# A change to a kernel

A Trainium2 kernel in raw Bass. Each change is traced through the code before it is run; then its result is given, and at the end why.

## The inputs

From the reference program:

~~~python
D_MODEL = 1024
BATCH = 1
SEQ = 256
DEPTH = 2
N_EVEN = (DEPTH + 1) // 2
N_ODD = DEPTH // 2
D_A = D_MODEL // 2
A_CONV = 3
D_B = D_MODEL // 2
POOL_WINDOWS = (2, 4, 8, 16)
POOL_GROUPS = len(POOL_WINDOWS)
POOL_GC = D_B // POOL_GROUPS
EV_IN = 3 * D_A + D_B
EV_MIX = D_A + D_B
D_C = D_MODEL // 2
HEAD_DIM = 64
H_C = D_C // HEAD_DIM
Q_BLOCK = 128
D_D = D_MODEL // 2
D_CONV = 31
OD_IN = 3 * D_C + H_C + 2 * D_D
OD_MIX = D_C + D_D
D_FF = int(math.ceil((8 * D_MODEL / 3) / 256) * 256)
ALPHA = (2.0 * DEPTH) ** 0.25
BETA = (8.0 * DEPTH) ** -0.25
LN_EPS = 1e-5
ATTN_HEADS = 8
ATTN_WIDTH = ATTN_HEADS * HEAD_DIM
GLA_HEADS = 4
GLA_DK = 64
GLA_DV = 128
GLA_K_WIDTH = GLA_HEADS * GLA_DK
GLA_V_WIDTH = GLA_HEADS * GLA_DV
GLA_GATE_RANK = 16
GLA_TAU = 16.0
GLA_CHUNK = 64
MIX_WIDTH = ATTN_WIDTH + GLA_V_WIDTH
IN_WIDTH = 3 * ATTN_WIDTH + 2 * GLA_K_WIDTH + 2 * GLA_V_WIDTH + GLA_GATE_RANK
D_FF_2 = -(-8 * D_MODEL // (3 * 256)) * 256
ROPE_THETA = 500000.0
def setup_inputs(seed=0):
    out = dict(first_inputs(seed))
    for name, value in second_inputs(seed + 1).items():
        if name != "x":
            out[name + "_2"] = value
    return out
def setup_inputs(seed=0):
    import zlib
    import numpy as np
    out = dict(_drawn_inputs(seed))
    spreads = {}
    factors = {'od_cn_b': 3.993}
    for name, (base, spread) in spreads.items():
        noise = np.random.default_rng([zlib.crc32(name.encode()), seed]).standard_normal(out[name].shape)
        drawn = base * np.exp(spread * noise) if base else spread * noise
        out[name] = __import__('jax').numpy.asarray(drawn.astype(out[name].dtype))
    for name, factor in factors.items():
        out[name] = (out[name] * factor).astype(out[name].dtype)
    return out
~~~

## The kernel

This version passes the check below. Parts that the changes do not touch are left out, as marked.

~~~python
from contextlib import ExitStack
import concourse.bass as bass
from concourse import mybir
ALU = mybir.AluOpType
ACT = mybir.ActivationFunctionType
AX_X = mybir.AxisListType.X
F32 = mybir.dt.float32
F32R = mybir.dt.float32r
I32 = mybir.dt.int32
P = 128
D = 1024
SEQ = 256
NT = SEQ // P
# ... lines 14 to 28 left out
TAPS = 31
# ... lines 30 to 43 left out
OD_COLS = (1544, 2056, 0, 512, 1024)
HY_COLS = (1536, 0, 512, 2048, 2560, 1024)
COLS = (EV_COLS, OD_COLS, HY_COLS, HY_COLS)
OD_F = 1536
HY_LOW = 3072
GATES = 8
TINY = {1: (0, GATES), 2: (GATES, RANK), 3: (GATES + RANK, RANK)}
TINY_W = GATES + 2 * RANK
LEVELS = (128, 64, 32, 16, 8, 4, 2, 1)
C_IDENT = 0
C_ONE = C_IDENT + P
C_CAUSAL = C_ONE + 1
C_DIL = C_CAUSAL + P
C_COS = C_DIL + 3 * P
C_SIN = C_COS + NT * ROPE_HALF
C_LEVEL = C_SIN + NT * ROPE_HALF
C_POOL = C_LEVEL + (len(LEVELS) - 1) * P
C_EYE = C_POOL + len(WINDOWS) * PAD
N_CONST = C_EYE + 32
R_EVCONV, R_PSCALE, R_DW, R_DWB, R_CNG, R_CNB, R_GLAB = 0, 3, 4, 35, 36, 37, 38
N_ROWS = 39
PROW = 16 * 7
PARAMS = 16 * 9
# ... lines 67 to 72 stand in the diff
    c = np.zeros((P, N_CONST), np.float32)
    i = np.arange(P)
    c[:, C_IDENT:C_IDENT + P] = np.eye(P)
    c[:, C_ONE] = 1.0
    c[:, C_CAUSAL:C_CAUSAL + P] = np.where(i[:, None] >= i[None, :], 0.0, -MASKED)
    def dilated(dist):
        n = sum(((dist >= 0) & (dist <= w) & (dist % d == 0)).astype(np.int64) for w, d in DILATED)
        return np.where(n > 0, -np.log(np.maximum(n, 1)), -MASKED)
    near = i[:, None] - i[None, :]
    c[:, C_DIL:C_DIL + P] = dilated(near)
    c[:, C_DIL + P:C_DIL + 2 * P] = dilated(near + P)
    c[:, C_DIL + 2 * P:C_DIL + 3 * P] = dilated(near)
    inv = np.float32(ROPE_THETA) ** (-(np.arange(ROPE_HALF, dtype=np.float32) * 2.0) / np.float32(2 * ROPE_HALF))
    ang = np.arange(SEQ, dtype=np.float32)[:, None] * inv.astype(np.float32)[None, :]
    for t in range(NT):
        c[:, C_COS + ROPE_HALF * t:C_COS + ROPE_HALF * (t + 1)] = np.cos(ang[P * t:P * (t + 1)])
        c[:, C_SIN + ROPE_HALF * t:C_SIN + ROPE_HALF * (t + 1)] = np.sin(ang[P * t:P * (t + 1)])
    for n, m in enumerate(LEVELS[1:]):
        blk = i // (2 * m)
        right = i // m % 2
        c[:, C_LEVEL + P * n:C_LEVEL + P * (n + 1)] = (
            (blk[:, None] == blk[None, :]) & (right[:, None] == 0) & (right[None, :] == 1))
    for g, w in enumerate(WINDOWS):
# ... lines 96 to 98 left out
def tap_quads(taps):
    import numpy as np
    quads = np.zeros((4 * QUADS, HALF), np.float32)
    quads[:TAPS] = taps
# ... lines 103 to 106 left out
        self.sem, self.per, self.layers = sem, per, layers
    def at(self, layer, i):
        return self.layers.index(layer) * self.per + i + 1
class Chain:
    def __init__(self, eng, sem):
        self.eng, self.sem, self.n = eng, sem, 0
    def step(self, ins):
        self.n += 1
        ins.then_inc(self.sem, 1)
        return self.n
    def settle(self, n=None):
        self.eng.wait_ge(self.sem, self.n if n is None else n)
# ... lines 119 to 124 left out
def blocks_kernel(nc, a, out):
    ctx = ExitStack()
    with ctx:
        top = [1280]
        def place(name, shape, dt, at=None):
            size = 4
            for n in shape[1:]:
                size *= n
            if at is None:
                at = top[0]
                top[0] += (size + 31) // 32 * 32
            return nc.alloc_sbuf_tensor_at(name, list(shape), dt, offset=at), at
        w_hi, _ = place("w_hi", [P, N_W, 2 * CH], F32R)
        w_lo, at_wl = place("w_lo", [P, N_W, 2 * CH], F32R)
        raw, _ = place("raw", [P, N_W, 2 * CH], F32, at_wl)
        x, _ = place("x", [P, NT, D], F32)
        a_hi, at_a = place("a_hi", [P, KD, SEQ], F32R)
        a_lo, _ = place("a_lo", [P, KD, SEQ], F32R)
        h_hi, at_h = place("h_hi", [P, KF, SEQ], F32R)
        h_lo, at_hl = place("h_lo", [P, KF, SEQ], F32R)
        rows, at_rows = place("rows", [P, 3, D], F32)
        nbuf, _ = place("nbuf", [P, D], F32)
        const, _ = place("const", [P, N_CONST], F32)
        pcol, _ = place("pcol", [P, 4, N_ROWS], F32)
        w_up, _ = place("w_up", [2 * RANK, 2, SEQ], F32)
        tiny_hi, _ = place("tiny_hi", [P, KD, GATES], F32R)
        tiny_lo, _ = place("tiny_lo", [P, KD, GATES], F32R)
        low_w, _ = place("low_w", [P, KD, 2, 2, RANK], F32R)
        fbias, _ = place("fbias", [GATES, 1], F32)
        quads, _ = place("quads", [P, 2, QUADS, 4], F32)
        stat, _ = place("stat", [P, 160], F32)
        silu, at_s = place("silu", [P, 2, NT, FC], F32)
# ... lines 157 to 162 stand in the diff
        squares, _ = place("squares", [P, D], F32, at_s)
        Y_LO = KF - KD
        at_m = at_h + KD * SEQ * 4
        def scratch(name, shape, slot):
            return place(name, shape, F32, int(at_m + 4096 * slot))[0]
        def late(name, shape, byte):
            return place(name, shape, F32, at_a + byte)[0]
        p_qk = scratch("p_qk", [P, NT, D], 0)
        qT, _ = place("qT", [P, 4, SEQ], F32, at_hl + Y_LO * SEQ * 4)
        kT, _ = place("kT", [P, 4, SEQ], F32, at_h)
        p_v = scratch("p_v", [P, NT, CH], 2)
        y_tok = scratch("y_tok", [P, NT, CH], 6)
        N_PROBS = 4
        probs = late("probs", [P, N_PROBS, 3 * P], 0)
        probsT = late("probsT", [P, 2, 3 * P], 6144)
        o_bias, _ = place("o_bias", [P, HEADS, 3 * P], F32, at_rows + 4 * D)
        cum_rows = nc.dram_tensor("cum_rows", (GATES, SEQ), F32, kind="Internal").ap()
        e_pc = scratch("e_pc", [P, NT, CH], 0)
        e_cT = scratch("e_cT", [P, 4, SEQ], 0)
        e_pv = scratch("e_pv", [P, NT, CH], 1)
        e_m = scratch("e_m", [P, 4, SEQ], 1)
        e_pu = scratch("e_pu", [P, NT, CH], 2)
        e_pb = scratch("e_pb", [P, NT, CH], 3)
# ... lines 186 to 189 left out
        e_u, _ = place("e_u", [P, 4, PAD + SEQ], F32, at_h)
        e_sA, _ = place("e_sA", [P, 4, PAD + SEQ], F32, at_hl + Y_LO * SEQ * 4)
        e_edge, _ = place("e_edge", [P, 4, PAD], F32, at_hl + (Y_LO + 5) * SEQ * 4)
        PADT = TAPS - 1
# ... lines 194 to 197 left out
        o_pad = scratch("o_pad", [P, 2, PADT + SEQ], 4.125)
# ... lines 199 to 201 left out
        o_acc = (*(scratch(f"o_acc{b}", [P, SEQ], 6.5 + b / 4) for b in range(2)),
# ... lines 203 to 207 left out
        o_f, _ = place("o_f", [GATES, 4, SEQ], F32, at_s)
# ... lines 209 to 213 left out
        g_z, _ = place("g_z", [P, 2, SEQ], F32, at_s)
        g_e, _ = place("g_e", [P, 2, SEQ], F32, at_s + 2048)
        g_b, _ = place("g_b", [P, 2, SEQ], F32, at_s + 4096)
        g_lowT, _ = place("g_lowT", [2 * RANK, SEQ], F32, at_s + 6400)
        g_x = scratch("g_x", [P, 2, 2, SEQ], 6)
        g_att, _ = place("g_att", [P, 2 * GLA_H, P], F32, at_h + 4 * SEQ * 4)
        g_far, _ = place("g_far", [P, GLA_H, P], F32, at_hl + (Y_LO + 4) * SEQ * 4)
# ... lines 221 to 264 left out
        def sem(name):
            return ctx.enter_context(nc.semaphore(name))
        every = list(range(len(LAYERS)))
        attn = [1, 2, 3]
        hyb = [2, 3]
        def stage(name, per, layers=None):
            return Stage(sem(name), per, every if layers is None else layers)
# ... lines 272 to 277 left out
        acc_done, last_half = sem("acc_done"), sem("last_half")
        a_out = sem("a_out")
        silu_done, glu_done = sem("silu_done"), sem("glu_done")
        h_turned, h_high, h_low = stage("h_turned", NC), stage("h_high", NC), stage("h_low", NC)
        bounds = list(range(NB))
        x_turned, x_high, x_low = (stage(n, 4, bounds) for n in ("x_turned", "x_high", "x_low"))
        acc_read = stage("acc_read", NT, bounds)
        spread = stage("spread", NT, [k for k in bounds if is_ln[k]])
        half_squared, half_gained, squared = (
            stage(n, NT, [k for k in bounds if not is_ln[k]]) for n in ("half_squared", "half_gained", "squared"))
        scaled = stage("scaled", NT, bounds)
        spread2 = stage("spread2", NT, [k for k in bounds if pre[k]])
        scaled2 = stage("scaled2", NT, [k for k in bounds if pre[k]])
        x_sum = stage("x_sum", NT, [k for k in bounds if pre[k]])
        x_ready = stage("x_ready", 2 * NT, bounds)
        act_step, dve_step, pool_step = sem("act_step"), sem("dve_step"), sem("pool_step")
        set_up, tiny_high, params_turned, params_out = sem("set_up"), sem("tiny_high"), sem("params_turned"), sem("params_out")
        tiny_done = sem("tiny_done")
        e_turned, e_act, e_dve = stage("e_turned", 10, [0]), stage("e_act", 4, [0]), stage("e_dve", 4, [0])
        e_pooled, e_high, e_low = stage("e_pooled", 1, [0]), stage("e_high", 6, [0]), stage("e_low", 6, [0])
        o_gated, o_turned, o_padded = stage("o_gated", 3, [1]), stage("o_turned", 3, [1]), stage("o_padded", 1, [1])
        o_fsum, o_fbiased, o_fcum = (stage(n, 1, [1]) for n in ("o_fsum", "o_fbiased", "o_fcum"))
        o_soft = stage("o_soft", 1, [1])
# ... lines 301 to 309 stand in the diff
        logits, lows, weighed = stage("logits", HEADS, attn), stage("lows", HEADS, attn), stage("weighed", HEADS, attn)
        p_turned, attended = stage("p_turned", HEADS, attn), stage("attended", HEADS, attn)
        tile_attended = stage("tile_attended", 1, attn)
        p_even, p_odd_a, p_odd_v = stage("p_even", HEADS // 2, attn), stage("p_odd_a", HEADS // 2, [1]), stage("p_odd_v", HEADS // 2, hyb)
        shared = stage("shared", NT, attn)
        a_spread, a_scaled, a_normed = (stage(n, NT, hyb) for n in ("a_spread", "a_scaled", "a_normed"))
        y_turned, y_high, y_low = stage("y_turned", 4, attn), stage("y_high", 4, attn), stage("y_low", 4, attn)
        l_sum, l_out, z_done, z_out, z_log = (stage(n, 1, hyb) for n in ("l_sum", "l_out", "z_done", "z_out", "z_log"))
        gqk_turned, gqk_out = stage("gqk_turned", 2, hyb), stage("gqk_out", 2, hyb)
        NL = len(LEVELS)
        g_diff, g_exp, g_scaled = (stage(n, NL, hyb) for n in ("g_diff", "g_exp", "g_scaled"))
        g_pair, g_kept = stage("g_pair", NL + 1, hyb), stage("g_kept", NL + 1, hyb)
        g_done, g_spread, g_rooted, g_normed = (stage(n, NT, hyb) for n in ("g_done", "g_spread", "g_rooted", "g_normed"))
        def w_in(l):
            return a["ev_w_in"][0] if l == 0 else a["od_w_in"][0] if l == 1 else a["w_in_2"][l - 2]
        def w_out(l):
            return a["ev_w_out"][0] if l == 0 else a["od_w_out"][0] if l == 1 else a["w_out_2"][l - 2]
        def w_ffn(l):
            if l < 2:
                both = a["ffn_w_in"][l].rearrange("(k p) (h c n) -> h p k c n", p=P, h=2, n=FC)
                return both[0], both[1]
            return tuple(a[n][l - 2].rearrange("(k p) (c n) -> p k c n", p=P, n=FC) for n in ("w_gate_2", "w_up_2"))
        def w_down(l):
# ... lines 333 to 386 left out
        prow_rows = (
            (R_EVCONV, a["ev_conv_w"][0]), (R_PSCALE, a["ev_pool_scale"]), (R_DW, a["od_dw_w"][0]), (R_DWB, a["od_dw_b"]),
# ... lines 389 to 391 left out
        def _(sp):
# ... lines 393 to 421 left out
            for l in every:
                win = w_in(l).rearrange("(k p) n -> k p n", p=P)
                for c, col in enumerate(COLS[l]):
                    for q in range(4):
# ... lines 426 to 430 left out
                        if (l, c, q) == (0, 0, 3):
                            for row, src in prow_rows:
                                sp.dma_start(prow[row:row + src.shape[0], :], src).then_inc(prow_in, 16)
# ... lines 434 to 452 left out
        def _(pe):
# ... lines 454 to 665 left out
                out_units(0, range(1, KD), 1)
            def odd_hook(c, q):
                if (c, q) == (0, 2):
                    tiny(1, 2, o_fsum)
                if (c, q) == (2, 0):
                    pe.wait_ge(o_gated.sem, o_gated.at(1, 0))
                    turn_blocks(0, o_d1, 0, o_turned)
                if (c, q) == (2, 1):
                    pe.wait_ge(o_gated.sem, o_gated.at(1, 1))
                    pe.wait_ge(o_fbiased.sem, o_fbiased.at(1, 0))
                    turn_quads(2, 0)
                if (c, q) == (2, 3):
                    pe.wait_ge(o_gated.sem, o_gated.at(1, 2))
                    pe.wait_ge(o_padded.sem, o_padded.at(1, 0))
                    turn_quads(0, 1)
                if (c, q) == (3, 2):
                    pe.wait_ge(o_fbiased.sem, o_fbiased.at(1, 0))
                    pe.wait_ge(a_out, out_at(1, 2, 1))
                    turn_qk(1, 0)
                if (c, q) == (4, 1):
                    pe.wait_ge(a_out, out_at(1, 3, 1))
                    pe.wait_ge(q_out.sem, q_out.at(1, 1))
                    turn_qk(1, 1)
# ... lines 689 to 694 stand in the diff
                turn_conv(1)
                pe.wait_ge(y_low.sem, y_low.at(1, 0))
                out_units(1, range(3), 0)
                pe.wait_ge(y_low.sem, y_low.at(1, 1))
                for t in range(NT):
                    pe.wait_ge(o_normed.sem, o_normed.at(1, t))
                    turn_tile(y_part(1, 2 + t)[2], o_z[:, t, :], y_turned)
                out_units(1, range(3, 4), 0)
                pe.wait_ge(shared.sem, shared.at(1, 1))
                out_units(1, range(1), 1)
                pe.wait_ge(y_low.sem, y_low.at(1, 2))
                out_units(1, range(4, KD), 0)
                out_units(1, range(1, 4), 1)
                pe.wait_ge(y_low.sem, y_low.at(1, 3))
                out_units(1, range(4, KD), 1)
            def turn_conv(t):
                for b in range(4):
                    tr = nc.tensor.transpose(tb[:, 2 + t, P * b:P * (b + 1)], o_acc[b][:, P * t:P * (t + 1)], ident)
                tr.then_inc(o_back.sem, 1)
            def hyb_hook(l):
                def hook(c, q):
                    if (c, q) == (0, 2):
                        low_rank(l, 0, l_sum)
# ... lines 718 to 832 left out
            def turn_quads(bank, i):
# ... lines 834 to 837 left out
                tr.then_inc(o_turned.sem, 1)
# ... lines 839 to 850 left out
            def attention(l):
                pe.wait_ge(q_out.sem, q_out.at(l, 1))
                pe.wait_ge(k_out.sem, k_out.at(l, 1))
                pair_logits(l, 0)
                pe.wait_ge(a_out, out_at(l, NA[l] - 1, 1))
                tap_quads_of(range(FIRST_QUADS))
                pair_logits(l, 1)
                head_turn(l, 0)
                head_turn(l, 1)
                for j in range(HEADS // 2):
                    tap_quads_of(range(FIRST_QUADS + PAIR_QUADS * j, FIRST_QUADS + PAIR_QUADS * (j + 1)))
                    if j == HEADS // 2 - 1:
                        last_values(l)
                        break
                    head_values(l, 2 * j)
                    if j + 2 < HEADS // 2:
                        pair_logits(l, j + 2)
                    head_values(l, 2 * j + 1)
                    head_turn(l, 2 * j + 2)
                    head_turn(l, 2 * j + 3)
# ... lines 871 to 934 left out
        def _(act):
# ... lines 936 to 959 left out
            def load_rows(k):
# ... lines 961 to 964 left out
                for slot, col, row in norm_rows(k):
                    if (k, slot) != (2, 1):
                        act.dma_start(rows[:, slot, col:col + row.shape[0]], row.partition_broadcast(P)).then_inc(rows_in, 16)
            def boundary(k, t):
                l, ffn = divmod(k, 2)
                def settle(before):
                    if pre[k]:
                        act.wait_ge(spread2.sem, spread2.at(k, before))
                    elif not is_ln[k]:
                        act.wait_ge(squared.sem, squared.at(k, before))
                if t == 1:
                    settle(0)
# ... lines 977 to 995 left out
                if t == 1:
                    settle(1)
# ... lines 998 to 1019 left out
            def even_step(c):
                if c == 1:
                    act.wait_ge(params_turned, 1)
                    nc.scalar.activation(pcol[:, :, :], tb[:, 3, 0:4 * N_ROWS].rearrange("p (b r) -> p b r", b=4),
# ... lines 1024 to 1031 left out
            def even_rest():
                for g in range(4):
                    act.wait_ge(e_turned.sem, e_turned.at(0, 6 + g // 2))
                    nc.scalar.activation(h_hi[:, 4 + g, :], tb[:, g // 2, SEQ * (g % 2):SEQ * (g % 2 + 1)], ACT.Copy,
                                         scale=pcol[:, g, R_PSCALE:R_PSCALE + 1]).then_inc(e_high.sem, 1)
# ... lines 1037 to 1045 left out
            def odd_step(c, end):
                if c == 1:
# ... lines 1048 to 1051 left out
                    act.wait_ge(o_turned.sem, o_turned.at(1, 0))
                    act.wait_ge(o_gated.sem, o_gated.at(1, 2))
                    nc.scalar.activation(o_pad[:, :, PADT:], blocks(0), ACT.Copy).then_inc(o_padded.sem, 1)
# ... lines 1055 to 1067 left out
            def log_sigmoid_part(z, z_abs, e, soft, ready, done, l):
                act.wait_ge(ready.sem, ready.at(l, 0))
                chain.step(nc.scalar.activation(z_abs, z, ACT.Abs))
                chain.settle()
                chain.step(nc.scalar.activation(e, z_abs, ACT.Exp, scale=-1.0))
                chain.settle()
                nc.scalar.activation(soft, e, ACT.Ln, bias=1.0).then_inc(done.sem, 1)
            def odd_rest():
                attention(1)
                for slot, col, row in norm_rows(2)[1:]:
                    act.dma_start(rows[:, slot, col:col + row.shape[0]], row.partition_broadcast(P)).then_inc(rows_in, 16)
                for i in range(2):
                    act.wait_ge(o_tapped.sem, o_tapped.at(1, i))
                    nc.scalar.activation(o_acc[2 + i][:, :], acc[:, 1 + 2 * i, 0:SEQ], ACT.Identity,
                                         bias=pcol[:, 2 + i, R_DWB:R_DWB + 1]).then_inc(o_fourth.sem, 1)
                split_y(1, (0, 1))
                feed(U_C[1] + 4)
                for t in range(NT):
                    act.wait_ge(y_turned.sem, y_turned.at(1, 2 + t))
                    for b in range(4):
                        ins = nc.scalar.activation(o_y[:, t, b, :], tb[:, t, P * b:P * (b + 1)], ACT.Silu,
                                                   scale=pcol[:, b, R_CNG:R_CNG + 1], bias=pcol[:, b, R_CNB:R_CNB + 1])
# ... lines 1090 to 1092 left out
                    chain.settle()
# ... lines 1094 to 1096 left out
            def hyb_step(l, c, end):
                if c == 0:
# ... lines 1099 to 1102 left out
                    for b in range(2):
                        col = 2 * (l - 2) + b
                        ins = nc.scalar.activation(g_z[:, b, :], tb[:, 2, SEQ * b:SEQ * (b + 1)], ACT.Identity,
                                                   bias=pcol[:, col, R_GLAB:R_GLAB + 1])
# ... lines 1107 to 1109 left out
                    chain.settle()
# ... lines 1111 to 1147 left out
            def spread_quads(i, bank):
                act.wait_ge(o_turned.sem, o_turned.at(1, 1 + i))
                turned = tb[:, bank:bank + 2, :].rearrange("p k (b n) -> p (k b) n", b=2)
                for j in range(4):
                    rows_j, n = slice(32 * j, 32 * (j + 1)), min(SEQ, XW - PADT + j)
                    nc.scalar.activation(o_x[i][rows_j, :, PADT - j:PADT - j + n], turned[rows_j, :, 0:n],
# ... lines 1154 to 1170 left out
            def attention(l):
                for j in range(HEADS // 2):
                    weights(l, 2 * j)
                    weights(l, 2 * j + 1)
                    turned_weights(l, 2 * j)
                    turned_weights(l, 2 * j + 1)
# ... lines 1177 to 1220 left out
            for l in every:
# ... lines 1222 to 1268 left out
                if l == 0:
                    act.dma_start(const[:, P:C_POOL], a["shape_consts"][:, P:C_POOL]).then_inc(const_in, 16)
                    act.dma_start(quads[:, :, :, :].rearrange("p b q g -> p (b q g)"), a["dw_quads"]).then_inc(quads_in, 16)
# ... lines 1272 to 1286 left out
        def _(dve):
# ... lines 1288 to 1313 left out
            def boundary(k, t, first=0, second=0):
# ... lines 1315 to 1321 left out
                if is_ln[k]:
                    for h in range(2):
                        xh = x[:, t, CH * h:CH * (h + 1)]
                        ins = V.scalar_tensor_tensor(xh, xh, ALPHA, acc[:, 2 * t + h, :], ALU.mult, ALU.add)
# ... lines 1326 to 1328 left out
                    for h in range(2):
                        if h == 0:
                            chain.settle()
# ... lines 1332 to 1334 left out
                    chain.settle()
                    V.bn_aggr(mv[:, t, :], bn[:, t, :, :].rearrange("p h s -> p (h s)")).then_inc(spread.sem, 1)
                    dve.wait_ge(spread.sem, spread.at(k, t))
                    chain.step(V.scalar_tensor_tensor(xt, xt, mv[:, t, 0:1], rows[:, 0, :], ALU.subtract, ALU.mult))
                    chain.settle()
# ... lines 1340 to 1342 left out
                    for h in range(2):
                        part = slice(CH * h, CH * (h + 1))
                        ins = V.scalar_tensor_tensor(xt[:, part], xt[:, part], rstd[:, t:t + 1], rows[:, 1, part], ALU.mult, ALU.add)
# ... lines 1346 to 1349 left out
                    if pre[k]:
                        chain.settle()
                else:
                    if t == 1 and k + 1 < NB:
                        dve.wait_ge(x_turned.sem, x_turned.at(k + 1, 1))
                    if (k, t) == (NB - 1, 1):
                        V.tensor_tensor(nbuf[:, 0:CH], acc[:, 2 * t, :], rows[:, 0, 0:CH], ALU.mult).then_inc(half_gained.sem, 1)
                        dve.wait_ge(half_gained.sem, half_gained.at(k, t))
                        dve.wait_ge(squared.sem, squared.at(k, t))
                        V.tensor_tensor(nbuf[:, CH:D], acc[:, 2 * t + 1, :], rows[:, 0, CH:D], ALU.mult).then_inc(acc_read.sem, 1)
                    else:
                        V.tensor_tensor(nbuf[:, CH:D], acc[:, 2 * t + 1, :], rows[:, 0, CH:D], ALU.mult).then_inc(half_gained.sem, 1)
                        dve.wait_ge(half_squared.sem, half_squared.at(k, t))
                        V.tensor_tensor(nbuf[:, 0:CH], acc[:, 2 * t, :], rows[:, 0, 0:CH], ALU.mult).then_inc(acc_read.sem, 1)
                    dve.wait_ge(acc_read.sem, acc_read.at(k, t))
                    dve.wait_ge(scaled.sem, scaled.at(k, t))
                    if k == NB - 1:
                        for h in range(2):
                            part = slice(CH * h, CH * (h + 1))
                            V.scalar_tensor_tensor(xt[:, part], nbuf[:, part], rstd[:, t:t + 1], xt[:, part], ALU.mult,
                                                   ALU.add).then_inc(x_ready.sem, 1)
                        dve.wait_ge(x_ready.sem, x_ready.at(k, 2 * t + 1))
                        return
                    ins = V.scalar_tensor_tensor(xt, nbuf[:, :], rstd[:, t:t + 1], xt, ALU.mult, ALU.add)
                if not pre[k]:
                    dve.wait_ge(x_ready.sem, x_ready.at(k, 2 * t + 1))
                else:
# ... lines 1377 to 1380 left out
                    if t == 0:
                        chain.step(V.tensor_tensor(nbuf[:, :], xt, pre_row(k), ALU.mult))
                        chain.settle()
# ... lines 1384 to 1386 left out
                    for h in range(2):
                        part = slice(CH * h, CH * (h + 1))
                        if t == 0:
                            V.tensor_scalar(nbuf[:, part], nbuf[:, part], rstd2[:, t:t + 1], None, ALU.mult).then_inc(x_ready.sem, 1)
                        else:
                            V.scalar_tensor_tensor(nbuf[:, part], xt[:, part], rstd2[:, t:t + 1], pre_row(k)[:, part], ALU.mult,
                                                   ALU.mult).then_inc(x_ready.sem, 1)
# ... lines 1394 to 1404 left out
            def even_step(c):
                if c == 1:
                    for i in range(2):
                        dve.wait_ge(e_act.sem, e_act.at(0, i))
                        dve.wait_ge(e_turned.sem, e_turned.at(0, 3))
                        V.tensor_tensor(e_m[:, 2 * i:2 * i + 2, :], blocks(2 + i), e_cT[:, 2 * i:2 * i + 2, :], ALU.mult).then_inc(e_dve.sem, 1)
                    dve.wait_ge(e_dve.sem, e_dve.at(0, 1))
                    for tap in range(3):
                        chain.settle()
                        for b in range(4):
                            w = pcol[:, b, R_EVCONV + 2 - tap:R_EVCONV + 3 - tap]
                            if tap == 0:
                                chain.step(V.tensor_scalar(e_y[:, b, :], e_m[:, b, :], w, None, ALU.mult))
                            else:
                                chain.step(V.scalar_tensor_tensor(e_y[:, b, tap:], e_m[:, b, 0:SEQ - tap], w, e_y[:, b, tap:],
                                                                  ALU.mult, ALU.add))
                if c == 2:
# ... lines 1422 to 1424 left out
                    chain.settle()
                    W = PAD + SEQ
                    chain.step(V.tensor_tensor(e_sA[:, :, 1:W], e_u[:, :, 1:W], e_u[:, :, 0:W - 1], ALU.add))
                    chain.settle()
                    chain.step(V.tensor_tensor(e_sB[:, 1:4, 3:W], e_sA[:, 1:4, 3:W], e_sA[:, 1:4, 1:W - 2], ALU.add))
                    chain.settle()
                    chain.step(V.tensor_tensor(e_sA[:, 2:4, 7:W], e_sB[:, 2:4, 7:W], e_sB[:, 2:4, 3:W - 4], ALU.add))
                    chain.settle()
                    chain.step(V.tensor_tensor(e_sB[:, 3, 15:W], e_sA[:, 3, 15:W], e_sA[:, 3, 7:W - 8], ALU.add))
                    chain.settle()
                    dve.wait_ge(const_in, 16 * 2)
                    sums = (e_sA, e_sB, e_sA, e_sB)
                    for g in range(4):
                        chain.step(V.tensor_tensor(e_edge[:, g, :], sums[g][:, g, PAD:2 * PAD],
                                                   const[:, C_POOL + PAD * g:C_POOL + PAD * (g + 1)], ALU.mult))
                        chain.step(V.scalar_tensor_tensor(e_pool[:, g, :], sums[g][:, g, PAD:], 1.0 / WINDOWS[g], e_u[:, g, PAD:],
                                                          ALU.mult, ALU.subtract))
                    chain.settle()
                    V.tensor_tensor(e_pool[:, :, 0:PAD], e_edge[:, :, :], e_u[:, :, PAD:2 * PAD], ALU.subtract).then_inc(e_pooled.sem, 1)
            def even_rest():
                for g in range(4):
                    dve.wait_ge(e_high.sem, e_high.at(0, 1 + 2 * (g // 2)))
                    V.scalar_tensor_tensor(h_lo[:, Y_LO + 4 + g, :], tb[:, g // 2, SEQ * (g % 2):SEQ * (g % 2 + 1)],
                                           pcol[:, g, R_PSCALE:R_PSCALE + 1], h_hi[:, 4 + g, :].bitcast(F32),
                                           ALU.mult, ALU.subtract).then_inc(e_low.sem, 1)
                feed(U_B[0] + 4)
                for i in range(2):
                    dve.wait_ge(e_turned.sem, e_turned.at(0, 8 + i))
                    V.tensor_tensor(e_y[:, 2 * i:2 * i + 2, :], blocks(2 + i), e_y[:, 2 * i:2 * i + 2, :], ALU.mult).then_inc(e_dve.sem, 1)
                for i in range(2):
                    dve.wait_ge(e_high.sem, e_high.at(0, 4 + i))
                    V.tensor_tensor(h_lo[:, Y_LO + 2 * i:Y_LO + 2 * i + 2, :], e_y[:, 2 * i:2 * i + 2, :],
                                    h_hi[:, 2 * i:2 * i + 2, :].bitcast(F32), ALU.subtract).then_inc(e_low.sem, 1)
                feed(U_C[0])
                narrow_low()
                feed(U_C[0] + 2)
            def narrow_low():
                dve.wait_ge(tiny_high, 1)
# ... lines 1463 to 1469 stand in the diff
                    k, b = taps.pop(0)
                    w, src = pcol[:, b, R_DW + k:R_DW + k + 1], o_pad[:, b, k:k + SEQ]
                    if k == 0:
                        ins = V.tensor_scalar(o_acc[b][:, :], src, w, pcol[:, b, R_DWB:R_DWB + 1], ALU.mult, ALU.add)
                    else:
                        chain.settle(tap_step[b])
                        ins = V.scalar_tensor_tensor(o_acc[b][:, :], src, w, o_acc[b][:, :], ALU.mult, ALU.add)
                    if taps:
                        tap_step[b] = chain.step(ins)
                    else:
                        ins.then_inc(o_conv.sem, 1)
            def edges(i):
                dve.wait_ge(o_turned.sem, o_turned.at(1, 2 * i))
                for j in range(4):
                    chain.step(V.memset(o_x[i][32 * j:32 * (j + 1), :, 0:PADT - j], 0.0))
                V.memset(o_x[i][96:P, :, XW - 1:XW], 0.0).then_inc(o_edged.sem, 1)
            def gate(t):
                def done(ins):
                    if t == 0:
                        chain.step(ins)
                    else:
                        ins.then_inc(o_gated.sem, 1)
                done(V.tensor_tensor(o_d1[:, t, 0:2 * P], o_d1[:, t, 0:2 * P], o_d2[:, t, 0:2 * P], ALU.mult))
                for i in range(2):
                    part = slice(P * (2 + i), P * (3 + i))
                    four = [u[:, t, part].rearrange("p (g c) -> p g c", g=4).unsqueeze(2).broadcast_to([P, 4, 4, 32])
                            for u in (o_d1, o_d2)]
                    done(V.tensor_tensor(o_rep[i][:, t, :, :, :], four[0], four[1], ALU.mult))
            def odd_step(c, end):
                if c == 1:
                    dve.wait_ge(quads_in, 16)
                    dve.wait_ge(const_in, 16 * 2)
                    eye = const[:, C_EYE:C_EYE + 32].unsqueeze(1).broadcast_to([P, 4 * QUADS, 32])
                    for i in range(2):
                        V.tensor_tensor(o_w[i][:, :, :, :].rearrange("p q g c -> p (q g) c"), eye,
                                        quads[:, i, :, :].rearrange("p q g -> p (q g)").unsqueeze(2).broadcast_to([P, 4 * QUADS, 32]),
                                        ALU.mult).then_inc(o_built.sem, 1)
                    for t in range(NT):
                        dve.wait_ge(a_out, out_at(1, 1, t))
                        gate(t)
                        feed(end - 4)
                    dve.wait_ge(o_soft.sem, o_soft.at(1, 0))
                    chain.step(V.scalar_tensor_tensor(o_f[:, 0, :], o_f[:, 0, :], 0.0, o_f[:, 3, :], ALU.min, ALU.subtract))
                    chain.settle()
                    dve.wait_ge(const_in, 16 * 3)
                    ones = const[0:GATES, C_ONE:C_ONE + 1].broadcast_to([GATES, SEQ])
# ... lines 1516 to 1536 stand in the diff
                    chain.step(V.tensor_tensor(o_bias[:, :, 2 * P:3 * P], o_bias[:, :, 2 * P:3 * P], causal, ALU.add))
                    edges(1)
                    feed(end)
                if c == 4:
# ... lines 1541 to 1547 stand in the diff
                    chain.step(V.bn_stats(c_bn[:, t, :], tb[:, 2 + t, :]))
                    chain.settle()
                    V.bn_aggr(c_mv[:, t, :], c_bn[:, t, :]).then_inc(o_spread.sem, 1)
                    split_y(1, (0, 1) if t == 0 else ())
                for t in range(NT):
                    dve.wait_ge(o_scaled.sem, o_scaled.at(1, t))
                    dve.wait_ge(o_spread.sem, o_spread.at(1, t))
                    V.tensor_scalar(o_z[:, t, :], tb[:, 2 + t, :], c_mv[:, t, 0:1], c_rstd[:, t:t + 1], ALU.subtract,
                                    ALU.mult).then_inc(o_normed.sem, 1)
                feed(U_C[1] + 2)
                for t in range(NT):
                    dve.wait_ge(y_high.sem, y_high.at(1, 2 + t))
                    tok = slice(P * t, P * (t + 1))
                    V.tensor_tensor(h_lo[:, Y_LO + 4:Y_LO + 8, tok], o_y[:, t, :, :], h_hi[:, 4:8, tok].bitcast(F32),
                                    ALU.subtract).then_inc(y_low.sem, 1)
                feed(U_C[1] + 4)
            def rope(l):
                dve.wait_ge(a_out, out_at(l, 2, 1))
                v = p_qk[:, :, :].rearrange("p t (h d) -> p t h d", d=HD)
                x1, x2 = v[:, :, :, 0:ROPE_HALF], v[:, :, :, ROPE_HALF:2 * ROPE_HALF]
                full = [P, NT, 2 * HEADS, ROPE_HALF]
                def table(at):
                    return const[:, at:at + NT * ROPE_HALF].rearrange("p (t d) -> p t d", t=NT).unsqueeze(2).broadcast_to(full)
                prod = nbuf[:, :].rearrange("p (i t h d) -> p i t h d", i=4, t=NT, h=2 * HEADS)
                for i, (u, at) in enumerate(((x1, C_COS), (x2, C_SIN), (x2, C_COS), (x1, C_SIN))):
                    chain.step(V.tensor_tensor(prod[:, i], u, table(at), ALU.mult))
                chain.settle()
                chain.step(V.tensor_tensor(x1, prod[:, 0], prod[:, 1], ALU.subtract))
                V.tensor_tensor(x2, prod[:, 2], prod[:, 3], ALU.add).then_inc(roped.sem, 1)
            def hyb_step(l, c, end):
                if c == 1:
# ... lines 1579 to 1581 left out
                    chain.settle()
                    ones = const[:, C_ONE:C_ONE + 1].broadcast_to([P, SEQ])
                    for b in range(2):
                        chain.step(V.tensor_tensor_scan(g_b[:, b, :], ones, g_z[:, b, :], 0.0, ALU.mult, ALU.add))
                    chain.settle()
                if c == 1:
                    chain.step(V.memset(g_att[:, :, :], 0.0))
                    chain.settle()
# ... lines 1590 to 1601 left out
            def output_gate(l, t):
                dve.wait_ge(a_out, out_at(l, 4, t))
                dve.wait_ge(rows_in, rows_at(2 * l))
                chain.step(V.tensor_tensor(g_r[:, t, :], g_r[:, t, :], rows[:, 2, HALF:D], ALU.mult))
            def level_distance(l, n):
                m = LEVELS[n]
                b, z = (level_view(u[:, :, :], m) for u in (g_b, g_z))
                mid = b[:, :, 0, m - 1:m].broadcast_to([P, NT * P // m, m])
# ... lines 1610 to 1613 left out
            def level_factors(l, n):
# ... lines 1615 to 1620 left out
                chain.step(V.tensor_tensor(o[:, :, 1, :], e[:, :, 1, :], q[:, :, 1, :], ALU.mult))
                V.tensor_tensor(o[:, :, 0, :], e[:, :, 0, :], k[:, :, 0, :], ALU.mult).then_inc(g_scaled.sem, 1)
            def keep(l, n):
                dve.wait_ge(g_pair.sem, g_pair.at(l, n))
                for par in range(2):
                    pair = tb[:, par, :]
                    if n == 0:
                        ins = V.copy_predicated(g_att[:, 4 * par:4 * par + 4, :],
                                                ident.bitcast(I32).unsqueeze(1).broadcast_to([P, 4, P]),
# ... lines 1630 to 1632 left out
                    else:
# ... lines 1634 to 1637 left out
                        ins = V.copy_predicated(dst, mask.unsqueeze(1).broadcast_to([P, 4, P // (2 * m), m]), src)
# ... lines 1639 to 1641 left out
            def linear_norm(l, t):
                dve.wait_ge(g_rooted.sem, g_rooted.at(l, t))
                for h in range(GLA_H):
                    cols = slice(GLA_DV * h, GLA_DV * (h + 1))
                    ins = V.scalar_tensor_tensor(g_o[:, t, cols], acc[:, 1 + 2 * t, cols], g_rstd[:, t, h:h + 1], g_r[:, t, cols],
                                                 ALU.mult, ALU.mult)
# ... lines 1648 to 1650 left out
            def hyb_rest(l):
# ... lines 1652 to 1654 left out
                for t in range(NT):
                    dve.wait_ge(a_scaled.sem, a_scaled.at(l, t))
                    V.scalar_tensor_tensor(y_tok[:, t, :], y_tok[:, t, :], a_rstd[:, t:t + 1], rows[:, 2, 0:HALF], ALU.mult,
                                           ALU.mult).then_inc(a_normed.sem, 1)
# ... lines 1659 to 1664 left out
            def head_lows(l, h):
# ... lines 1666 to 1669 left out
                for t, part in enumerate((slice(0, P), slice(P, 3 * P))):
                    bias = o_bias[:, h, part] if LAYERS[l] == "odd" else const[:, C_DIL + part.start:C_DIL + part.stop]
                    ins = V.tensor_tensor_reduce(probs[:, at, part], tb[:, h % 2, part], bias, 1.0, -3.0 * MASKED, ALU.add, ALU.min,
# ... lines 1673 to 1676 left out
            def attention(l, beside):
                tile_done(dve, 1, l, "A", NA[l] - 1)
                for j in range(HEADS // 2):
                    head_lows(l, 2 * j)
                    head_lows(l, 2 * j + 1)
                    beside(j)
# ... lines 1683 to 1700 left out
            def share(l, ahead=None):
                dve.wait_ge(weighed.sem, weighed.at(l, HEADS - 1))
                chain.step(V.reciprocal(share_of[:, :, :], total[:, :, :]))
                chain.settle()
                tok = o_tok if LAYERS[l] == "odd" else y_tok
                for t in range(NT):
# ... lines 1707 to 1709 left out
                    V.tensor_tensor(heads(tok[:, t, :], HEADS), heads(acc[:, 2 * t, :], HEADS),
                                    share_of[:, t, :].unsqueeze(2).broadcast_to([P, HEADS, HD]), ALU.mult).then_inc(shared.sem, 1)
# ... lines 1712 to 1718 left out
            def glu_part(l, c, r, t):
# ... lines 1720 to 1722 left out
                V.tensor_tensor(glu[:, FFN_BUF[r], t, :], silu[:, FFN_BUF[r], t, :], ps[:, FFN_BANK[r][t], FC:2 * FC],
                                ALU.mult).then_inc(glu_done, 1)
# ... lines 1725 to 1798 left out
        def _(pool):
# ... lines 1800 to 1808 left out
                    if sent:
                        pool.wait_ge(params_in, 16 * sent)
                    nc.gpsimd.dma_start(tiny_raw[:, k, c0:c0 + w], src[:, k, :]).then_inc(params_in, 16)
                    sent += 1
            nc.gpsimd.dma_start(fbias[:, :], a["od_forget_b"].rearrange("o g -> g o")).then_inc(params_in, 16)
            for part in range(2):
                nc.gpsimd.dma_start(w_up[RANK * part:RANK * (part + 1), :, :],
                                    a["gla_w_gate_up_2"].rearrange("l k n -> k l n")).then_inc(params_in, 16)
            def root(dst, src, scale, eps, st, n):
                chain.step(nc.gpsimd.tensor_scalar(dst, src, scale, eps, ALU.mult, ALU.add))
                chain.settle()
                nc.gpsimd.tensor_tensor(dst, dst, minus_half[:, 0:n], ALU.pow).then_inc(st.sem, 1)
            def boundary(k):
                for t in range(NT):
                    one = slice(t, t + 1)
                    if is_ln[k]:
                        pool.wait_ge(spread.sem, spread.at(k, t))
                        root(rstd[:, one], mv[:, t, 1:2], 1.0, LN_EPS, scaled, 1)
                    else:
                        pool.wait_ge(squared.sem, squared.at(k, t))
                        chain.step(nc.gpsimd.tensor_scalar(rstd[:, one], ssq[:, t, 0:1], ssq[:, t, 1:2], RMS_EPS, ALU.add, ALU.add))
                        chain.settle()
                        nc.gpsimd.tensor_tensor(rstd[:, one], rstd[:, one], minus_half[:, 0:1], ALU.pow).then_inc(scaled.sem, 1)
# ... lines 1832 to 1839 stand in the diff
                if LAYERS[l] == "hyb":
                    for t in range(NT):
                        pool.wait_ge(g_spread.sem, g_spread.at(l, t))
                        root(g_rstd[:, t, :], g_ssq[:, t, :], 1.0 / GLA_DV, RMS_EPS, g_rooted, GLA_H)
                    for t in range(NT):
                        pool.wait_ge(a_spread.sem, a_spread.at(l, t))
                        root(a_rstd[:, t:t + 1], a_ssq[:, t:t + 1], 1.0 / HALF, RMS_EPS, a_scaled, 1)
                boundary(2 * l)
                boundary(2 * l + 1)
INPUTS = (
    "x", "ev_w_in", "ev_conv_w", "ev_pool_w", "ev_pool_scale", "ev_w_out", "od_w_in", "od_forget_b", "od_dw_w",
    "od_dw_b", "od_cn_g", "od_cn_b", "od_w_out", "ln_mix_g", "ln_mix_b", "ln_ffn_g", "ln_ffn_b", "ffn_w_in",
    "ffn_w_out", "mix_pre_norm_2", "mix_post_norm_2", "ffn_pre_norm_2", "ffn_post_norm_2", "w_in_2",
    "gla_w_gate_up_2", "gla_b_gate_2", "gla_out_norm_2", "attn_out_norm_2", "w_out_2", "w_gate_2", "w_up_2",
    "w_down_2",
)
def kernel(**inputs):
    import concourse.bacc as bacc
    import numpy as np
    from concourse.bass_utils import run_bass_kernel_spmd
    nc = bacc.Bacc("TRN2", target_bir_lowering=False, num_devices=1, dynamic_dma_scratch_size=1024)
    arrays = {name: np.ascontiguousarray(inputs[name]) for name in INPUTS}
    arrays["shape_consts"] = shape_constants()
# ... lines 1863 to 1868 left out
~~~

## The check

Each version is built for the chip and then run in the instruction-level simulator with its race detector on. The run must end, and the outputs must be finite and agree with the reference within bounds. A version can fail by a data race, a semaphore race, a deadlock, NaN or inf, wrong values, a read of memory that it has not written, or a refusal by the build. The simulator fills memory that was never written with NaN and refuses most reads of bytes that still belong to an earlier tile. The race detector takes semaphore waits and drains, with what follows from them, as order. Queue order serves between TensorE's matmuls and transposes, except in the row-tile case below; on another engine it does not order a compute instruction's write after an earlier compute instruction's read, whatever the distance. It also counts as data races, when nothing orders them, two engines on one PSUM bank and 32-partition quadrant, reads included; two matmuls from different row tiles of one tiling mode into one bank and quadrant; and two Pool instructions in which different Q7 cores both read or both write the same 16 partitions, the cores being counted from each operand's start partition. A wait on an engine's compute instruction covers its earlier compute instructions. Most reads of SBUF or PSUM bytes last written under another tensor's name are refused, padding included.

## Change 1, to the kernel above

~~~diff
--- before.py
+++ after.py
@@ -67,6 +67,7 @@
 N_W = 12
 HALVED = 3
 LOOP = 3
+AT_ONCE = 8
 MOVE_AFTER = {3: NC - 4, 7: NC - 3, 11: NC - 2, 13: NC - 1}
 def shape_constants():
     import numpy as np
@@ -157,6 +158,7 @@
         glu, _ = place("glu", [P, 2, NT, FC], F32)
         turned, _ = place("turned", [P, LOOP, 4, 2, NT, 32], F32)
         moved, _ = place("moved", [P, LOOP, 4, 2 * NT, 32], F32)
+        o_prod, _ = place("o_prod", [P, AT_ONCE, SEQ], F32)
         assert top[0] <= nc.SBUF_PARTITION_SIZE_BYTES, top[0]
         tiny_raw, _ = place("tiny_raw", [P, KD, TINY_W], F32, at_s)
         prow, _ = place("prow", [N_ROWS, HALF], F32, at_s + 4096)
@@ -301,9 +303,9 @@
         cum_kept, cum_spread = sem("cum_kept"), sem("cum_spread")
         o_built, o_edged, o_quad = stage("o_built", 2, [1]), stage("o_edged", 2, [1]), stage("o_quad", 8, [1])
         o_tapped, o_fourth = stage("o_tapped", 2, [1]), stage("o_fourth", 2, [1])
-        quads_in = sem("quads_in")
+        quads_in, o_edge_set = sem("quads_in"), sem("o_edge_set")
         moved_in = [sem(f"moved_in{r}") for r in range(LOOP)]
-        o_conv, o_back, o_spread, o_scaled = stage("o_conv", 1, [1]), stage("o_back", NT, [1]), stage("o_spread", NT, [1]), stage("o_scaled", NT, [1])
+        o_conv, o_conv2, o_back, o_spread, o_scaled = stage("o_conv", 1, [1]), stage("o_conv2", 1, [1]), stage("o_back", NT, [1]), stage("o_spread", NT, [1]), stage("o_scaled", NT, [1])
         o_normed, o_silu = stage("o_normed", NT, [1]), stage("o_silu", NT, [1])
         roped = stage("roped", 1, hyb)
         qk_turned, q_out, k_out = stage("qk_turned", 4, attn), stage("q_out", 2, attn), stage("k_out", 2, attn)
@@ -689,6 +691,7 @@
             def odd_rest():
                 attention(1)
                 pe.wait_ge(o_conv.sem, o_conv.at(1, 0))
+                pe.wait_ge(o_conv2.sem, o_conv2.at(1, 0))
                 pe.wait_ge(o_fourth.sem, o_fourth.at(1, 1))
                 turn_conv(0)
                 turn_y(1, shared, 0)
@@ -1463,7 +1466,7 @@
                 V.tensor_tensor(low_w[:, :, :, 1, :], tiny_raw[:, :, GATES:].rearrange("p k (l r) -> p k l r", l=2),
                                 low_w[:, :, :, 0, :].bitcast(F32), ALU.subtract)
                 V.tensor_tensor(tiny_lo[:, :, :], tiny_raw[:, :, 0:GATES], tiny_hi[:, :, :].bitcast(F32), ALU.subtract).then_inc(tiny_done, 1)
-            taps = [(k, b) for k in range(TAPS) for b in range(2)]
+            taps = [(k, 0) for k in range(TAPS)]
             tap_step = {}
             def convolve(n):
                 for _ in range(min(n, len(taps))):
@@ -1516,21 +1519,21 @@
                     V.tensor_tensor_scan(o_f[:, 1, :], ones, o_f[:, 0, :], 0.0, ALU.mult, ALU.add).then_inc(o_fcum.sem, 1)
                     dve.wait_ge(o_turned.sem, o_turned.at(1, 0))
                     dve.wait_ge(o_gated.sem, o_gated.at(1, 2))
-                    chain.step(V.memset(o_pad[:, :, 0:PADT], 0.0))
-                    chain.settle()
+                    V.memset(o_pad[:, :, 0:PADT], 0.0).then_inc(o_edge_set, 1)
+                    dve.wait_ge(o_edge_set, 1)
                     edges(0)
                     dve.wait_ge(o_padded.sem, o_padded.at(1, 0))
                     dve.wait_ge(o_turned.sem, o_turned.at(1, 1))
-                    convolve(12)
+                    convolve(6)
                     for _ in range(4):
                         feed(fed[0] + 1)
-                        convolve(2)
+                        convolve(1)
                 if c == 2:
                     for _ in range(4):
-                        convolve(3)
+                        convolve(2)
                         feed(fed[0] + 1)
                 if c == 3:
-                    convolve(4)
+                    convolve(2)
                     dve.wait_ge(cum_spread, 16)
                     causal = const[:, C_CAUSAL:C_CAUSAL + P].unsqueeze(1).broadcast_to([P, HEADS, P])
                     chain.step(V.tensor_tensor(o_bias[:, :, 0:P], o_bias[:, :, P:2 * P], causal, ALU.add))
@@ -1541,7 +1544,7 @@
                     feed(end)
                     chain.settle()
             def odd_rest():
-                attention(1, lambda j: convolve(7))
+                attention(1, lambda j: convolve(3))
                 share(1)
                 for t in range(NT):
                     dve.wait_ge(o_back.sem, o_back.at(1, t))
@@ -1832,8 +1835,33 @@
                     if pre[k]:
                         pool.wait_ge(spread2.sem, spread2.at(k, t))
                         root(rstd2[:, one], ssq2[:, one], 1.0 / D, RMS_EPS, scaled2, 1)
+            def convolve():
+                pool.wait_ge(o_padded.sem, o_padded.at(1, 0))
+                pool.wait_ge(o_edge_set, 1)
+                for k in range(0, TAPS, AT_ONCE):
+                    n = min(AT_ONCE, TAPS - k)
+                    edge = o_pad[:, 1, k:k + SEQ]
+                    row = [list(d) for d in edge.ap]
+                    near = bass.AP(tensor=edge.tensor, offset=edge.offset, ap=[row[0], [1, n], [1, SEQ]])
+                    each = pcol[:, 1, R_DW + k:R_DW + k + n].unsqueeze(2).broadcast_to([P, n, SEQ])
+                    chain.step(nc.gpsimd.tensor_tensor(o_prod[:, 0:n, :], near, each, ALU.mult))
+                    chain.settle()
+                    while n > 1:
+                        more = n // 2
+                        chain.step(nc.gpsimd.tensor_tensor(o_prod[:, 0:more, :], o_prod[:, 0:more, :], o_prod[:, n - more:n, :], ALU.add))
+                        chain.settle()
+                        n -= more
+                    if k:
+                        chain.step(nc.gpsimd.tensor_tensor(o_acc[1][:, :], o_acc[1][:, :], o_prod[:, 0, :], ALU.add))
+                    else:
+                        pool.wait_ge(o_turned.sem, o_turned.at(1, 1))
+                        chain.step(nc.gpsimd.tensor_copy(o_acc[1][:, :], o_prod[:, 0, :]))
+                    chain.settle()
+                nc.gpsimd.tensor_scalar(o_acc[1][:, :], o_acc[1][:, :], pcol[:, 1, R_DWB:R_DWB + 1], None,
+                                        ALU.add).then_inc(o_conv2.sem, 1)
             for l in every:
                 if LAYERS[l] == "odd":
+                    convolve()
                     for t in range(NT):
                         pool.wait_ge(o_spread.sem, o_spread.at(l, t))
                         root(c_rstd[:, t:t + 1], c_mv[:, t, 1:2], 1.0, LN_EPS, o_scaled, 1)
~~~

### Trace

**1. The diff, hunk by hunk.**
- `AT_ONCE = 8`.
- `o_prod`, [P, 8, 256] F32, takes a fresh SBUF range after `moved`.
- New semaphore `o_edge_set`.
- New stage `o_conv2`, with one increment in layer 1.
- PE `odd_rest` gains a wait on `o_conv2`.
- `taps` shrinks from 62 pairs to the 31 of block 0.
- The `o_pad` edge memset now signals `o_edge_set` instead of the DVE chain.
- The tap counts become 6, 4×1, 4×2, 2 and 4×3.
- Pool gains `convolve()`, run in layer 1 before the `o_spread` loop. It reads `o_pad[:, 1]` and `pcol`, and writes `o_prod` and `o_acc[1]`.

**2. Space.** The bytes per partition are summed with CH = 512, KF = 22, FC = 256, RANK = 16, PAD = 16 and QUADS = 8.
- Base 1280, `w_hi` and `w_lo` 49152 each: 99584.
- `x` 8192, `a_hi` and `a_lo` 16384: 124160.
- `h_hi` and `h_lo` 45056: 169216.
- `rows` 12288, `nbuf` 4096: 185600.
- `const` 1761 columns, padded to 7072: 192672.
- `pcol` 640, `w_up` 2048, both `tiny` 512, `low_w` 2048, `fbias` 32, `quads` 256, `stat` 640: 198848.
- `silu` and `glu` 8192, `turned` and `moved` 12288: 219328.
- `o_prod` 8192: 227520.

The Trainium skill's SBUF page gives 224 KiB active, which is 229376, so 1856 bytes remain. That page's 16 KiB scratch cannot be the reserve here: the old total already exceeds 208 KiB, and the kernel sets `dynamic_dma_scratch_size=1024` and starts at 1280. The assertion holds on these figures.

**3. Are all DVE taps still issued?** In c = 1 there are 6 + 4 = 10. In c = 2, 4×2 makes 18. In c = 3, 2 makes 20. `beside(j)` runs for j = 0 to 3 and takes 3, 3, 3 and 2, making 31. The pop of (30, 0) empties the list, so that instruction takes `ins.then_inc(o_conv.sem, 1)`. Every tap with k > 0 first does `chain.settle(tap_step[0])`, which is set by the tap before it. The accumulation is ordered and `o_conv` fires once.

**4. Does moving the memset out of the chain lose a settle?** `dve.wait_ge(o_edge_set, 1)` waits for that memset, and a wait on an instruction covers the engine's earlier ones. The earlier chain steps stay covered. The semaphore has one incrementer and threshold 1 for both waiters, so no other increment can meet the wait.

**5. Are `o_pad` and `pcol` ready for Pool?** ACT writes `o_pad[:, :, PADT:]` and increments `o_padded`. DVE writes columns 0 to 29 of both blocks and increments `o_edge_set`. Pool waits for both, so all 286 columns carry the name `o_pad`. `pcol` is filled by ACT in `even_step`, before the ACT instruction that raises `o_padded`, so that wait covers it too. The later DVE taps only read `o_pad`.

**6. Is `near` in bounds and correctly shaped?** `edge.ap` is the partition pair plus [1, 256], since the block index drops out. The new pattern is partition, [1, n], [1, 256], at offset k. Element (j, s) is `o_pad[:, 1, k+j+s]`.
- At k = 0, n = 8, the last column is 262.
- At k = 16, n = 8, it is 278.
- At k = 24, n = 7, it is 24 + 6 + 255 = 285, the last of 286.

The later dims step within the row, as the skill requires. Overlap is harmless in a source. `each` takes columns `R_DW + k` onward, 4 to 34 over the four trips, which are exactly the 31 taps. All operands are SBUF and start at partition 0, so each Q7 core meets only its own 16 partitions.

**7. Does the tree sum every product?** With n = 8, `more` = 4 adds rows 4:8 into 0:4, then 2, then 1. With n = 7, `more` = 3 adds rows 4:7 into 0:3 and keeps row 3. Then n = 4 halves twice. In each add, the second source is disjoint from the output and the first matches it exactly. Each step has a `chain.settle()` after it, so the next trip's product overwrites `o_prod` only after its reader has finished. Trip 0 copies into `o_acc[1]`, trips 1 to 3 add, and the bias is added once at the end. The result equals the old sum apart from fp32 rounding.

**8. Can Pool write `o_acc[1]` while an older tenant is in use?** Its bytes lie at scratch slot 6.75 to 7, inside a reused area. The old DVE path reached its first `o_acc` write after `o_turned(1,0)`, `o_gated(1,2)`, `o_padded` and `o_turned(1,1)`. Pool waits on `o_padded`, which ACT issues after `o_turned(1,0)` and `o_gated(1,2)`, and on `o_edge_set`, which DVE issues after the same two. It then waits `pool.wait_ge(o_turned.sem, o_turned.at(1, 1))` just before the copy. `o_gated(1,2)` covers all DVE gate reads of `o_d1` and `o_d2`; `o_turned(1,1)` covers the first quad transposes. The set matches the old one.

**9. Does PE read `o_acc[1]` too early?** `turn_conv(0)` transposes all four accumulators after `o_conv`, `o_conv2` and `o_fourth`. The Pool bias instruction carries `o_conv2`, and the wait covers its predecessors. `turn_conv(1)` follows on the same queue.

**10. Can later writers overtake Pool's reads of `o_pad`?** These reads used to finish on DVE before `share(1)`; now Pool may still be reading then.
- `o_z` is written after `o_scaled`, which Pool raises after `convolve()`.
- `o_y` is written after `y_turned` of the `o_z` tiles, hence later still.
- `split_y` writes y parts in the first KD rows of `h_hi` and the rows of `h_lo` from `Y_LO`. These are below `at_m` and from slot 7 up, clear of slots 4.125 to 4.69.
- The attention buffers were already live beside taps reading `o_pad`.
- `o_tok`, written by `share(1)` with no wait on Pool, has its placement left out. No overlap can be asserted, but this is an unproven neighbour.

**11. Is there a cycle?** Pool waits for ACT's `o_padded`, DVE's `o_edge_set` and PE's `o_turned(1,1)`, all reached in the projection phase. None depends on new Pool work: `boundary(1)` has finished before `convolve()` begins. PE then waits for `o_conv2`, DVE for `o_back`, and Pool next for `o_spread`. The path is forward only.

**12. Are the Pool operations legal?** Multiply, add, copy and tensor-scalar on fp32 SBUF are ordinary elementwise work. The access patterns have three dims. Sharing a port with DVE costs time, not order.

**13. Weighing.** No printed line yields a fault. The riskiest new access is Pool's first write of `o_acc[1]` over reused scratch, closed by its `o_turned(1,1)` wait together with `o_padded`. Residual doubt sits with the unseen place of `o_tok` and the 1856-byte margin. The version is expected to pass.

Verdict before the run: it passes the check (chance of passing: 85 in 100).

### Result

The version passed the check. It also gave the right result on a Trainium2 chip.

## Why change 1 passed

A near version failed with a data race:

~~~text
RaceCondition: Single-core race (core 0)
WRITE(o_acc1_107) without proper synchronization with prior op READ(o_rep2_99) which is PE instruction #1327, but this WRITE is only synchronized with PE instructions through #1309.
Prior Instruction I-2838 :  PE Matmult out=[dt.float32@ps_set+3712:[[4096, 128], [1, 128]]] in=[dt.float32@const_59_set:[[1665, 128], [1, 128]], dt.float32@o_rep2_99_set+768:[[1024, 128], [1, 128]]] start_tensor_calc=True stop_tensor_calc=True is_transpose=True tile_size=(128, 128) tile_position=(0, 0) 
[cut]
~~~

From that version to this one:

~~~diff
--- before.py
+++ after.py
@@ -1855,4 +1855,5 @@
                         chain.step(nc.gpsimd.tensor_tensor(o_acc[1][:, :], o_acc[1][:, :], o_prod[:, 0, :], ALU.add))
                     else:
+                        pool.wait_ge(o_turned.sem, o_turned.at(1, 1))
                         chain.step(nc.gpsimd.tensor_copy(o_acc[1][:, :], o_prod[:, 0, :]))
                     chain.settle()
~~~

The most fragile point is Pool's first write of `o_acc[1]`. That buffer sits in reused scratch, and Pool's earlier waits do not cover every reader of the bytes. `pool.wait_ge(o_padded.sem, o_padded.at(1, 0))` and `pool.wait_ge(o_edge_set, 1)` bring in `o_turned(1,0)` and `o_gated(1,2)`. PE's later `turn_quads(2, 0)`, issued at `(c, q) == (2, 1)`, still reads the gated quads and is not among them.

The line that holds it is `pool.wait_ge(o_turned.sem, o_turned.at(1, 1))`, placed directly before `nc.gpsimd.tensor_copy(o_acc[1][:, :], o_prod[:, 0, :])`.

The near version lacks only that line. Its message names WRITE(o_acc1_107) against READ(o_rep2_99) by PE instruction #1327, with synchronization only through #1309. The read is a transpose, I-2838, likely one of those that `turn_quads(2, 0)` closes with `tr.then_inc(o_turned.sem, 1)`.

Before the change, DVE wrote both `o_acc[0]` and `o_acc[1]`, and its `dve.wait_ge(o_turned.sem, o_turned.at(1, 1))` before `convolve` protected them. Moving block 1 to Pool meant that Pool needed that wait too; DVE keeps its own for block 0. The deciding rule comes from the code and the message: a write over reused bytes must wait for the last reader on another engine.

The trace in hindsight. The forecast was right. Step 8 decided it: it quotes the `o_turned(1,1)` wait and says that it covers the first quad transposes, the read in the near version's message.

Step 2 is false at "1761 columns, padded to 7072". The message gives `const` a row of 1665, which fits a `ROPE_HALF` of 8 from the `prod` view of `nbuf`. That pads to 6688, so the total is 227136, not 227520, and 2240 bytes remain, not the 1856 repeated in step 13. The assertion still holds.

Step 10 left the placement of `o_tok` open because its line is left out. The pass settles that no race arose there, and it settles the space doubt.

To carry over. When work that writes reused scratch moves from one engine to another, list every wait that the old engine passed before its first write there. Check that the new engine has each one, including waits for another engine's reads of the older tenant.
